# A change to a kernel

A Trainium2 kernel in Tile. Each change is traced through the code before it is run; then its result is given, and at the end why.

## The inputs

From the reference program:

~~~python
D_MODEL = 2048
BATCH = 1
SEQ = 512
DEPTH = 1
CHUNK = 64
Q_BLOCK = 128
D_MIX = D_MODEL
HGRN_WIDTH = D_MIX // 2
HGRN_DK = 128
HGRN_HEADS = HGRN_WIDTH // HGRN_DK
HGRN_DV = HGRN_WIDTH // HGRN_HEADS
FOX_WIDTH = D_MIX - HGRN_WIDTH
FOX_HEAD_DIM = 128
FOX_HEADS = FOX_WIDTH // FOX_HEAD_DIM
D_FF = ((8 * D_MODEL // 3 + 255) // 256) * 256
CONV_WIDTH = 3
EPS = 1e-6
FOX_GATE_BIAS_OFFSET = 2.0
IN_SIZES = (HGRN_HEADS * HGRN_DK, HGRN_HEADS * HGRN_DK, HGRN_WIDTH, HGRN_WIDTH,
            FOX_WIDTH, FOX_WIDTH, FOX_WIDTH, FOX_HEADS)
D_IN = sum(IN_SIZES)
kernel_name = "hymba_hgrn2_fox_convffn_block"
_drawn_inputs = setup_inputs
def setup_inputs(seed: int = 0) -> dict:
    key = jax.random.key(seed)
    ks = jax.random.split(key, 16)
    nrm = lambda k, shape, s: jax.random.normal(k, shape, jnp.float32) * s
    return {
        'x': nrm(ks[0], (BATCH, SEQ, D_MODEL), 1.0),
        'norm1_gain': 1.0 + nrm(ks[1], (DEPTH, D_MODEL), 0.02),
        'w_in': nrm(ks[2], (DEPTH, D_MODEL, D_IN), D_MODEL ** -0.5),
        'hgrn_lb_param': nrm(ks[3], (DEPTH + 1, HGRN_HEADS * HGRN_DK), 0.5),
        'hgrn_norm_gain': 1.0 + nrm(ks[4], (DEPTH, HGRN_DV), 0.02),
        'fox_gate_bias': FOX_GATE_BIAS_OFFSET + nrm(ks[5], (DEPTH, FOX_HEADS), 0.1),
        'w_out': nrm(ks[6], (DEPTH, D_MIX, D_MODEL), D_MIX ** -0.5),
        'norm2_gain': 1.0 + nrm(ks[7], (DEPTH, D_MODEL), 0.02),
        'w_ffn_gate': nrm(ks[8], (DEPTH, D_MODEL, D_FF), D_MODEL ** -0.5),
        'w_ffn_up': nrm(ks[9], (DEPTH, D_MODEL, D_FF), D_MODEL ** -0.5),
        'ffn_conv_w': nrm(ks[10], (DEPTH, CONV_WIDTH, D_FF), CONV_WIDTH ** -0.5),
        'ffn_conv_b': nrm(ks[11], (DEPTH, D_FF), 0.02),
        'w_ffn_down': nrm(ks[12], (DEPTH, D_FF, D_MODEL), D_FF ** -0.5),
        'final_norm_gain': 1.0 + nrm(ks[13], (D_MODEL,), 0.02),
    }
def setup_inputs(seed=0):
    import zlib
    import numpy as np
    out = dict(_drawn_inputs(seed))
    spreads = {}
    factors = {'norm1_gain': 2.73,
     'hgrn_norm_gain': 6.597,
     'fox_gate_bias': 3.868,
     'norm2_gain': 4.107,
     'ffn_conv_b': 6.111,
     'final_norm_gain': 2.776}
    for name, (base, spread) in spreads.items():
        noise = np.random.default_rng([zlib.crc32(name.encode()), seed]).standard_normal(out[name].shape)
        drawn = base * np.exp(spread * noise) if base else spread * noise
        out[name] = __import__('jax').numpy.asarray(drawn.astype(out[name].dtype))
    for name, factor in factors.items():
        out[name] = (out[name] * factor).astype(out[name].dtype)
    return out
~~~

## The kernel

This version passes the check below. Parts that the changes do not touch are left out, as marked.

~~~python
from contextlib import ExitStack
import concourse.bass as bass
import concourse.tile as tile
from concourse import mybir
from concourse._compat import with_exitstack
from concourse.masks import make_identity
F32 = mybir.dt.float32
F32R = mybir.dt.float32r
I32 = mybir.dt.int32
AF = mybir.ActivationFunctionType
ALU = mybir.AluOpType
AX = mybir.AxisListType
P = 128
T = 512
D = 2048
KT = D // P
NH = 8
FF = 5632
NF = FF // P
GF = 11
NG = NF // GF
EPS = 1e-6
SCALE = 128.0**-0.5
NEG = -1.0e30
RAW = 1024
PIECE = 512
NLATE = 4
ND = KT - NLATE
WOPEN = 4
FBW = 40
AHEAD = 2
WARM = 10
NPIECE_A = 72 * KT * P // PIECE
NPIECE_D = NF * KT * P // PIECE
QH = T // 2
KP = KT // 2
FORM = KP * P
LEAD = 2
DMA_SUMS = True
EVEN = 376
EVEN_CM = 24
EVEN_SM = 40
C_G1, C_G2, C_G3 = 0, 16, 32
C_LB = 48
C_HG = 64
C_CW = 65
C_CB = C_CW + 3 * NF
C_FB = C_CB + NF
N_C = C_FB + 1
@with_exitstack
def tile_hymba_block(ctx: ExitStack, tc: tile.TileContext, xT, wst, wgu, wdn, wfb, consts, out, out_t):
    nc = tc.nc
    v, s, pe, gp = nc.vector, nc.scalar, nc.tensor, nc.gpsimd
    pools = {}
    def opened(name, bufs, side="left", **kw):
        cm = tc.tile_pool(name=name, bufs=bufs, side=side, reuse_waits="tile", **kw)
        pools[name] = (cm, cm.__enter__())
        return pools[name][1]
    def closed(*names):
        for name in names:
            pools.pop(name)[0].__exit__(None, None, None)
    cp = opened("cp", 1)
    sm = opened("sm", 2)
    ev = opened("ev", 1)
    ev.tile([P, EVEN_SM], F32, name="even_sm")
    mm = opened("mm", 4, space=bass.MemoryType.PSUM)
    mx = opened("mx", 4, space=bass.MemoryType.PSUM)
    pa = opened("pa", 32)
    wr = opened("wr", 2)
    wp = opened("wp", 4)
    even = opened("even", 1, "right")
    even.tile([P, EVEN], F32, name="even")
    cm = opened("cm", 1, "right")
    cm.tile([P, EVEN_CM], F32, name="even_cm")
    po = opened("po", 34, "right")
    px = opened("px", 16, "right")
    def A(dt=F32):
        return pa.tile([P, T], dt, name="at", tag="a")
    def O(dt=F32, shape=(P, T)):
        return po.tile(list(shape), dt, name="ot", tag="o")
    def X():
        return px.tile([P, T], F32, name="xt", tag="x")
    def MM():
        return mm.tile([P, T], F32, name="mmt", tag="mm")
    def MX():
        return mx.tile([P, T], F32, name="mxt", tag="mx")
    def f32(ap):
        return ap.bitcast(F32)
    con = cp.tile([P, N_C], F32, name="con")
    s.dma_start(out=con, in_=consts)
    ones = cp.tile([P, P], F32, name="ones")
    gp.memset(ones, 1.0)
    lead = sm.tile([P, 1], F32, name="lead")
    s.activation(lead, ones[:, 0:1], AF.Copy)
    warm = MX()
    for _ in range(WARM):
        pe.matmul(warm[:, 0:P], lhsT=ones, rhs=ones, start=True, stop=True)
    ident = cp.tile([P, P], F32, name="ident")
    make_identity(nc, ident)
    onesd = cm.tile([P, P], F32R, name="onesd")
    gp.memset(f32(onesd), 1.0 / P)
    epst = cp.tile([P, 1], F32, name="epst")
    gp.memset(epst, EPS)
    causal = cm.tile([P, P], F32, name="causal")
    gp.memset(causal, 1.0)
    gp.affine_select(out=causal, in_=causal, compare_op=ALU.is_ge, fill=0.0, base=0,
                     pattern=[[1, P]], channel_multiplier=-1)
    cmask = cm.tile([P, P], F32, name="cmask")
    gp.memset(cmask, 0.0)
    gp.affine_select(out=cmask, in_=cmask, compare_op=ALU.is_ge, fill=NEG, base=0,
                     pattern=[[-1, P]], channel_multiplier=1)
    class Stream:
        def __init__(self, src, npiece, wr, wp):
            self.src, self.npiece, self.wr, self.wp = src, npiece, wr, wp
            self.n = 0
            self.made = 0
            self.parts = {}
            self.pool = None
        def make(self):
            piece = self.made
            self.made += 1
            r, roff = divmod(piece * PIECE, RAW)
            if roff == 0:
                self.raw = self.wr.tile([P, RAW], F32, name="raw", tag="raw")
                width = PIECE if r == 0 else RAW
                for c in range(0, RAW, width):
                    nc.sync.dma_start(out=self.raw[:, c:c + width], in_=self.src[r, :, c:c + width])
            if self.pool is None:
                hi = self.wp.tile([P, PIECE], F32R, name="whi", tag="whi")
                lo = self.wp.tile([P, PIECE], F32R, name="wlo", tag="wlo")
            else:
                hi, lo = self.pool(F32R), self.pool(F32R)
            src = self.raw[:, roff:roff + PIECE]
            s.activation(hi, src, AF.Copy)
            v.tensor_tensor(lo, src, f32(hi), op=ALU.subtract)
            self.parts[piece] = (hi, lo)
        def piece(self, ahead):
            piece, off = divmod(self.n * P, PIECE)
            while self.made <= min(piece + ahead, self.npiece - 1):
                self.make()
            self.parts = {p: x for p, x in self.parts.items() if p >= piece}
            return *self.parts[piece], off
        def block(self, ahead=AHEAD):
            hi, lo, off = self.piece(ahead)
            self.n += 1
            return hi[:, off:off + P], lo[:, off:off + P]
        def four(self, ahead=AHEAD):
            hi, lo, _ = self.piece(ahead)
            self.n += 4
            return hi, lo
    ws = Stream(wst, NPIECE_A, wr, wp)
    side = []
    def run(e):
        while e[1] <= 0:
            n = next(e[0], None)
            if n is None:
                side.remove(e)
                break
            e[1] = n
    def start(gen):
        side.append([gen, 0])
        run(side[-1])
    def step():
        for e in list(side):
            e[1] -= 1
            run(e)
    def finish():
        while side:
            step()
    def mms(ps, blocks, hs, first=True, last=True, ts=slice(0, T)):
        n = len(blocks)
        for i, (k, a, b) in enumerate(blocks):
            xh, xl = hs[k]
            pe.matmul(ps, lhsT=a, rhs=xh[:, ts], start=(first and i == 0), stop=False)
            pe.matmul(ps, lhsT=a, rhs=xl[:, ts], start=False, stop=False)
            pe.matmul(ps, lhsT=b, rhs=xh[:, ts], start=False, stop=(last and i == n - 1))
    def unit(ps, ks, hs, first=True, last=True):
        for i, k in enumerate(ks):
            mms(ps, [(k, *ws.block())], hs, first and i == 0, last and i == len(ks) - 1)
            step()
    def split(src, new, scale=None):
        hi, lo = new(F32R), new(F32R)
        if scale is None:
            s.activation(hi, src, AF.Copy)
            v.tensor_tensor(lo, src, f32(hi), op=ALU.subtract)
        else:
            s.activation(hi, src, AF.Copy, scale=scale)
            v.scalar_tensor_tensor(lo, src, scale, f32(hi), op0=ALU.mult, op1=ALU.subtract)
        return hi, lo
    def square_acc(acc, src, first, eng=v):
        if first:
            s.activation(acc, src, AF.Square)
        else:
            sq = sm.tile([P, T], F32, name="sq", tag="sq")
            sq = sq[:, 0:src.shape[1]]
            s.activation(sq, src, AF.Square)
            eng.tensor_tensor(acc, acc, sq, op=ALU.add)
    def rms_stats(accs, put, gap=0):
        n = accs[0].shape[1]
        m = n // P
        if gap:
            yield gap
        st = MX()
        for i in range(m):
            for j, acc in enumerate(accs):
                pe.matmul(st[:, i:i + 1], lhsT=acc[:, i * P:(i + 1) * P], rhs=ones[:, 0:1],
                          start=(j == 0), stop=(j == len(accs) - 1))
        va = sm.tile([P, 4], F32, name="va")[:, 0:m]
        v.tensor_scalar(va, st[:, 0:m], 1.0 / D, EPS, op0=ALU.mult, op1=ALU.add)
        sd = sm.tile([P, 4], F32, name="sd")[:, 0:m]
        s.activation(sd, va, AF.Sqrt)
        r0 = sm.tile([P, 4], F32, name="r0")[:, 0:m]
        v.reciprocal(r0, sd)
        u = sm.tile([P, 4], F32, name="u")[:, 0:m]
        for i in range(m):
            r = r0[:, i:i + 1]
            v.tensor_scalar(u[:, i:i + 1], r, r, va[:, i:i + 1], op0=ALU.mult, op1=ALU.mult)
        v.tensor_scalar(u, u, -0.5, 1.5, op0=ALU.mult, op1=ALU.add)
        dg = sm.tile([P, T], F32, name="dg", tag="sq")[:, 0:n]
        for i in range(m):
            v.tensor_scalar(dg[:, i * P:(i + 1) * P], ident, u[:, i:i + 1], r0[:, i:i + 1],
                            op0=ALU.mult, op1=ALU.mult)
        if gap:
            yield gap
        bc = MX()
        pe.matmul(bc[:, 0:n], lhsT=ones, rhs=dg, start=True, stop=True)
        put(u, r0, bc[:, 0:n])
    hs = []
    acc1 = O()
    def load_x(k):
        xk = X()
        nc.sync.dma_start(out=xk, in_=xT[k * P:(k + 1) * P, :])
        hs.append(split(xk, A, con[:, C_G1 + k:C_G1 + k + 1]))
        return xk
    def v_unit(first=False):
        pss = [MM() for _ in range(4)]
        for k in range(KT):
            if first:
                before(k)
            hi, lo = ws.four(0 if first and k < 8 else AHEAD)
            xh, xl = hs[k]
            for i in range(4):
                ts = slice(i * P, (i + 1) * P)
                pe.matmul(pss[i], lhsT=xh[:, ts], rhs=hi, start=(k == 0), stop=False)
                pe.matmul(pss[i], lhsT=xl[:, ts], rhs=hi, start=False, stop=False)
                pe.matmul(pss[i], lhsT=xh[:, ts], rhs=lo, start=False, stop=(k == KT - 1))
                step()
            if first:
                after(k)
        return pss
    def v_out(pss):
        vt = []
        for i in range(4):
            t = X()
            if i % 2 == 0:
                s.activation(t, pss[i], AF.Copy, scale=rt1[:, i:i + 1])
            else:
                v.tensor_scalar_mul(t, pss[i], rt1[:, i:i + 1])
            vt.append(t)
        return vt
    def v_out_split(pss):
        vt = []
        for i in range(3):
            hi = px.tile([P, T], F32R, name="xt", tag="x")
            s.activation(hi, pss[i], AF.Copy, scale=rt1[:, i:i + 1])
            lo = px.tile([P, T], F32R, name="xt", tag="x")
            v.scalar_tensor_tensor(lo, pss[i], rt1[:, i:i + 1], f32(hi), op0=ALU.mult, op1=ALU.subtract)
            vt.append((hi, lo))
        t = X()
        v.tensor_scalar_mul(t, pss[3], rt1[:, 3:4])
        vt.append(t)
        return vt
    rt1 = cp.tile([P, 4], F32, name="rt1")
    R = cp.tile([P, T], F32, name="R", tag="R")
    def put1(u, r0, bc):
        v.tensor_tensor(rt1, u, r0, op=ALU.mult)
        s.activation(R, bc, AF.Copy)
    def before(k):
        for j in range(max(2 * k - 1, 0), min(2 * k + 1, KT)):
            xs.append(load_x(j))
        if k == 12:
            start(rms_stats([acc1], put1, 7))
    def after(k):
        for j in range(max(2 * k - 8, 0), min(2 * k - 6, KT)):
            square_acc(acc1, xs[j], j == 0, gp)
    xs = []
    vts = v_out(v_unit(True))
    lbp = con[:, C_LB:C_LB + 16].rearrange("p (r h) -> p r h", r=2)
    lmx = cp.tile([P, NH], F32, name="lmx")
    v.tensor_tensor(lmx, lbp[:, 0, :], lbp[:, 1, :], op=ALU.max)
    le = cp.tile([P, 2, NH], F32, name="le")
    for r in range(2):
        v.tensor_tensor(le[:, r, :], lbp[:, r, :], lmx, op=ALU.subtract)
    s.activation(le, le, AF.Exp)
    v.tensor_tensor(lmx, le[:, 0, :], le[:, 1, :], op=ALU.add)
    v.reciprocal(lmx, lmx)
    lb = cp.tile([P, NH], F32, name="lb")
    v.tensor_tensor(lb, le[:, 0, :], lmx, op=ALU.mult)
    lc = cp.tile([P, NH], F32, name="lc")
    v.tensor_tensor(lc, le[:, 1, :], lmx, op=ALU.mult)
    nlc = cp.tile([P, NH], F32, name="nlc")
    v.tensor_scalar_mul(nlc, lc, -1.0)
    fst = O()
    gp.memset(fst, 0.0)
    scl = {}
    for nm in ("qm", "qi", "km", "ke"):
        scl[nm] = [cm.tile([P, 4, 2], F32, name=f"s{nm}{b}") for b in range(2)]
        for b in range(2):
            gp.memset(scl[nm][b], 1.0)
    oo = {}
    def until(st, name):
        while name not in st:
            yield 1
    def project(st, name):
        ps = MM()
        unit(ps, range(KT), hs)
        st[name] = ps
    def hgrn_mix(h, vt, st):
        hd = h % 4
        vs = slice(hd * P, (hd + 1) * P)
        yield from until(st, "z")
        z = O()
        v.tensor_tensor(z, st["z"], R, op=ALU.mult)
# ... lines 324 to 336 left out
        ev = e.rearrange("p (c b t) -> p c b t", b=2, t=64)
# ... lines 338 to 344 left out
        v.tensor_tensor(z, z, ei, op=ALU.mult)
        def scaled(src, sc):
            t = O()
            v.tensor_tensor(t.rearrange("p (c b t) -> p c b t", b=2, t=64),
                            src.rearrange("p (c b t) -> p c b t", b=2, t=64),
                            sc.unsqueeze(3).broadcast_to([P, 4, 2, 64]), op=ALU.mult)
            return t
# ... lines 352 to 359 left out
        at = O()
# ... lines 361 to 377 left out
        for n, ts in ((P, slice(64, P)), (64, slice(0, 64))):
# ... lines 379 to 383 left out
        S = O()
# ... lines 385 to 397 left out
        parts = split(osq, O)
# ... lines 399 to 411 left out
    def hgrn_gate(st):
        yield from until(st, "g")
        g = O()
        v.tensor_tensor(g, st["g"], R, op=ALU.mult)
        sg = O()
        s.activation(sg, g, AF.Sigmoid)
        v.tensor_tensor(g, g, sg, op=ALU.mult)
        st["gate"] = g
    def hgrn(h, vt):
        st = {}
        start(hgrn_gate(st))
        start(hgrn_mix(h, vt, st))
        for name in "zqg":
            project(st, name)
    sel = cm.tile([FBW, NH], F32R, name="sel")
    cq = cm.tile([P, 4, NH], F32, name="cq")
    wfs, c2 = [], []
    def gate_weights():
        gp.memset(f32(sel), 0.0)
        s.activation(sel[0:NH], ident[0:NH, 0:NH], AF.Copy)
        s.activation(sel[32:FBW], ident[32:FBW, 32:FBW], AF.Copy)
        for i in range(2):
            raw = sm.tile([P, 8, NH], F32, name="wf")
            gp.dma_start(out=raw, in_=wfb[:, 8 * i:8 * i + 8])
            wf = O(F32R, (P, 8, FBW))
            gp.memset(f32(wf), 0.0)
            s.activation(wf[:, :, 0:NH], raw, AF.Copy)
            v.tensor_tensor(wf[:, :, 32:FBW], raw, f32(wf[:, :, 0:NH]), op=ALU.subtract)
            wfs.append(wf)
    def O8():
        return O(F32, (NH, T))
# ... lines 443 to 464 left out
        s2 = O8()
        v.tensor_tensor(s2, ex, ex, op=ALU.mult)
# ... lines 467 to 491 left out
    def gates():
        pf = MM()
        for k in range(KT):
            for i in range(2):
                pe.matmul(pf[0:FBW], lhsT=wfs[k // 8][:, k % 8], rhs=hs[k][i],
                          start=(k == 0 and i == 0), stop=(k == KT - 1 and i == 1))
        start(gates_mix(pf))
# ... lines 499 to 506 left out
    def fox_mix(h, vt, st):
# ... lines 508 to 523 left out
        last = sm.tile([P, P], F32, name="last")
        def scores(i):
# ... lines 526 to 535 left out
            nm = sm.tile([P, 1], F32, name="nm")
            v.reduce_max(nm, t[:, 0:n], axis=AX.X, negate=True)
            rs = sm.tile([P, 1], F32, name="rs")
# ... lines 539 to 556 left out
        ts = []
# ... lines 558 to 562 left out
        yield 7
        turn(3, ts[3])
        yield 5
        pout = MX()
        for j in range(3):
            hi, lo = vt[j]
            mms(pout[:, j * P:T], [(0, hi[:, vs], lo[:, vs])], [pts[j]], first=(j == 0), last=False,
                ts=slice(j * P, T))
        pe.matmul(pout[:, 3 * P:T], lhsT=vt[3][:, vs], rhs=last, start=False, stop=True)
        o = O()
        s.activation(o, pout, AF.Copy)
        oo[NH + h] = o
    def fox(h, vt):
        st = {}
        start(fox_mix(h, vt, st))
        for name in "kq":
            project(st, name)
    for half in range(2):
        vts = v_out_split(v_unit())
        for h in range(4 * half, 4 * half + 4):
            fox(h, vts)
    dr = opened("dr", 1, space=bass.MemoryType.DRAM)
    x1d = dr.tile([KT, P, T], F32, name="x1d")
    actd = dr.tile([NF, 2, P, T], F32, name="actd")
    os_ = {}
    pss = [MM() for _ in range(WOPEN)]
    for ps in pss:
        for k in range(KT - 1):
            if k not in os_:
                os_[k] = split(oo[k], A)
            unit(ps, [k], os_, first=(k == 0), last=False)
    finish()
    os_[KT - 1] = split(oo[KT - 1], A)
    closed("px", "po", "cm")
    tt = opened("tt", 1, "right")
    xr = opened("xr", 1, "right")
    NAMES = ("b11", "n2", "b21", "t3", "n1", "n4", "b22")
    forms = {n: [] for n in NAMES}
    acc2 = tt.tile([P, T], F32, name="acc2")
    def form_tiles(pool, name, j):
        return [pool.tile([P, QH], F32R, name=f"{name}{c}{j}") for c in "hl"]
    early = {(n, j): form_tiles(tt, n, j) for n in NAMES for j in range(KP - 1)}
    def form(name, j, src):
        hi, lo = early[name, j] if j < KP - 1 else form_tiles(tl, name, j)
        s.activation(hi, src, AF.Copy)
        v.tensor_tensor(lo, src, f32(hi), op=ALU.subtract)
        forms[name].append((hi, lo))
    def pair_forms(j, ha, hb):
        b11, b12, b21, b22 = ha[:, 0:QH], ha[:, QH:T], hb[:, 0:QH], hb[:, QH:T]
        def temp():
            return xr.tile([P, QH], F32, name="tq", tag="tq", bufs=2)
        form("b11", j, b11)
        n1, n2 = temp(), temp()
        v.tensor_tensor(n1, b11, b12, op=ALU.subtract)
        v.scalar_tensor_tensor(n2, n1, -1.0, b22, op0=ALU.mult, op1=ALU.subtract)
        form("n1", j, n1)
        form("n2", j, n2)
        form("b21", j, b21)
        v.tensor_tensor(n2, n2, b21, op=ALU.add)
        form("n4", j, n2)
        t3 = temp()
        v.tensor_tensor(t3, b22, b12, op=ALU.subtract)
        form("t3", j, t3)
        form("b22", j, b22)
    hg = []
    def x1_out(d, ps):
        t = xr.tile([P, T], F32, name="xr", tag="xr")
        gp.dma_start(out=t, in_=xT[d * P:(d + 1) * P, :])
        v.tensor_tensor(t, t, ps, op=ALU.add)
        nc.sync.dma_start(out=x1d[d], in_=t)
        square_acc(acc2, t, d == 0)
        g = xr.tile([P, T], F32, name="hg", tag="hg", bufs=2)
        s.activation(g, t, AF.Copy, scale=con[:, C_G2 + d:C_G2 + d + 1])
        hg.append(g)
        if d % 2 and d < KT - 1:
            pair_forms(d // 2, hg[d - 1], hg[d])
    for d, ps in enumerate(pss):
        unit(ps, [KT - 1], os_, first=False)
        x1_out(d, ps)
    for d in range(WOPEN, KT):
        ps = MM()
        unit(ps, range(KT), os_)
        x1_out(d, ps)
    closed("wp", "wr", "pa")
    wf = opened("wf", 8)
    tl = opened("tl", 1)
    pair_forms(KP - 1, hg[-2], hg[-1])
    closed("xr")
    R2 = cp.tile([P, T], F32, name="R2", tag="R")
    nR2 = tl.tile([P, T], F32, name="nR2")
    def put2(u, r0, bc):
        s.activation(R2, bc, AF.Copy)
        s.activation(nR2, bc, AF.Copy, scale=-1.0)
    start(rms_stats([acc2], put2, 5))
    wh = opened("wh", LEAD + 2)
    gt = opened("gt", 1)
    ORDER = ("a11", "s2", "a12", "s3", "s1", "a22", "s4")
    raw = {}
    def W():
        return wf.tile([P, FORM], F32, name="wq", tag="wq")
    def load(f, name, q, q2=None):
        t = raw[f, name] = W()
        nc.sync.dma_start(out=t, in_=wgu[f, q])
        if q2 is not None:
            gp.dma_start(out=t, in_=wgu[f, q2], accum_op=ALU.add)
    def loads(f):
        if DMA_SUMS:
            load(f, "s1", 0, 1)
            load(f, "a11", 2)
            load(f, "s3", 0, 2)
            load(f, "a12", 3)
            load(f, "a22", 1)
        else:
            load(f, "a21", 0)
            load(f, "a22", 1)
            load(f, "a11", 2)
            load(f, "a12", 3)
    def add(f, name, x, y, into=None):
        t = raw[f, name] = W() if into is None else into
        v.tensor_tensor(t, raw[f, x], raw[f, y], op=ALU.add)
    def sums(f):
        if not DMA_SUMS:
            add(f, "s1", "a21", "a22")
            add(f, "s3", "a21", "a11", raw[f, "a21"])
        add(f, "s2", "s1", "a11")
    ready = {}
    def prepare(g):
        f, i = divmod(g, 7)
        if f >= NF:
            return
        if i == 0:
            sums(f)
            if f + 1 < NF:
                loads(f + 1)
        name = ORDER[i]
        if name == "s2":
            add(f, "s4", "s2", "a12")
        t = raw.pop((f, name))
        hi = wh.tile([P, FORM], F32R, name="fhi", tag="fhi")
        lo = wh.tile([P, FORM], F32R, name="flo", tag="flo")
        s.activation(hi, t, AF.Copy)
        v.tensor_tensor(lo, t, f32(hi), op=ALU.subtract)
        ready[g] = (hi, lo)
    def product(g, ps, first=True):
        prepare(g + LEAD)
        hi, lo = ready.pop(g)
        rhs = forms[NAMES[g % 7]]
        for j in range(KP):
            a, b = hi[:, j * P:(j + 1) * P], lo[:, j * P:(j + 1) * P]
            th, tl = rhs[j]
            kw = {"skip_group_check": not first}
            pe.matmul(ps, lhsT=a, rhs=th, start=(first and j == 0), stop=False, **kw)
            pe.matmul(ps, lhsT=a, rhs=tl, start=False, stop=False, **kw)
            pe.matmul(ps, lhsT=b, rhs=th, start=False, stop=(j == KP - 1), **kw)
            step()
    def half(pool):
        return pool.tile([P, QH], F32, name="pq", tag="mm" if pool is mm else "mx")
    def G(name, shape=(P, T), dt=F32):
        return gt.tile(list(shape), dt, name=name, tag=name)
    def glu(f):
        cw = con[:, C_CW + 3 * f:C_CW + 3 * f + 3]
        g = 7 * f
        L, H = slice(0, QH), slice(QH, T)
        x, y, z, w = half(mm), half(mx), half(mm), half(mx)
        p1, u2, u3 = (G(n, (P, QH)) for n in ("p1", "u2", "u3"))
        a, uu = G("a"), G("uu")
        product(g, x)
        s.activation(p1, x, AF.Copy)
        product(g + 1, y)
        v.tensor_tensor(u2, p1, y, op=ALU.add)
        product(g + 2, x, first=False)
        s.activation(a[:, L], x, AF.Copy)
        product(g + 3, y, first=False)
        v.tensor_tensor(u3, p1, y, op=ALU.add)
        product(g + 4, z)
        v.tensor_tensor(uu[:, H], u3, z, op=ALU.add)
        product(g + 5, w)
        v.tensor_tensor(uu[:, L], u3, w, op=ALU.subtract)
        product(g + 6, z, first=False)
        v.tensor_tensor(a[:, H], u2, z, op=ALU.add)
        v.tensor_tensor(a, a, R2, op=ALU.mult)
        t = G("t")
        s.activation(t, a, AF.Identity, scale=cw[:, 2:3], bias=con[:, C_CB + f:C_CB + f + 1])
        v.scalar_tensor_tensor(t[:, 1:T], a[:, 0:T - 1], cw[:, 1:2], t[:, 1:T], op0=ALU.mult, op1=ALU.add)
        v.scalar_tensor_tensor(t[:, 2:T], a[:, 0:T - 2], cw[:, 0:1], t[:, 2:T], op0=ALU.mult, op1=ALU.add)
        v.tensor_tensor(uu, uu, nR2, op=ALU.mult)
        s.activation(t, t, AF.Silu)
        v.tensor_tensor(uu, uu, t, op=ALU.mult)
        hi, lo = G("ah", dt=F32R), G("al", dt=F32R)
        s.activation(hi, uu, AF.Copy)
        v.tensor_tensor(lo, uu, f32(hi), op=ALU.subtract)
        for i, part in enumerate((hi, lo)):
            nc.sync.dma_start(out=actd[f, i], in_=f32(part))
    loads(0)
    for g in range(LEAD):
        prepare(g)
    for f in range(NF):
        glu(f)
    closed("gt", "wh", "tl", "wf", "tt")
    wr = opened("wr", 3)
    wp = opened("wp", 4)
    pq = opened("pq", 50, "right")
    py = opened("py", 22, "right")
    ws = Stream(wdn, NPIECE_D, wr, wp)
    def Q(dt=F32):
        return pq.tile([P, T], dt, name="qt", tag="q")
    def O():
        return py.tile([P, T], F32, name="ot", tag="o")
    def A():
        return py.tile([P, T], F32, name="yt", tag="y", bufs=9)
    X = O
    def acts_of(f):
        parts = (Q(F32R), Q(F32R))
        for i, part in enumerate(parts):
            gp.dma_start(out=f32(part), in_=actd[f, i])
        return parts
    acts = [acts_of(f) for f in range(GF)]
    x1 = []
    for d in range(KT):
        t = X()
        gp.dma_start(out=t, in_=x1d[d])
        x1.append(t)
    for g in range(NG - 1):
        nxt = []
        for d in range(KT):
            ps = MX()
            unit(ps, range(GF), acts)
            v.tensor_tensor(x1[d], x1[d], ps, op=ALU.add)
            if d < GF:
                nxt.append(acts_of((g + 1) * GF + d))
        acts = nxt
    x1t, g3 = [], O()
    def turn_late():
        dg = sm.tile([P, T], F32, name="dg", tag="sq")
        for j in range(NLATE):
            v.tensor_scalar_mul(dg[:, j * P:(j + 1) * P], ident, con[:, C_G3 + ND + j:C_G3 + ND + j + 1])
        for i in range(4):
# ... lines 800 to 802 left out
            t = O()
            s.activation(t, pt, AF.Copy)
            x1t.append(t)
            yield 3
        pg = MX()
        pe.matmul(pg, lhsT=ones, rhs=dg, start=True, stop=True)
        s.activation(g3, pg, AF.Copy)
    start(turn_late())
    acc3 = O()
    for d in range(ND):
        ps = MX()
# ... lines 814 to 819 left out
    part = sm.tile([P, 4], F32, name="part")
    def sums3():
        yield 5
        st = MX()
        for i in range(4):
            pe.matmul(st[:, i:i + 1], lhsT=acc3[:, i * P:(i + 1) * P], rhs=ones[:, 0:1], start=True, stop=True)
        v.tensor_scalar(part, st[:, 0:4], 1.0 / D, EPS, op0=ALU.mult, op1=ALU.add)
    def gained(i):
        ys = {}
        for d in range(0, ND, 4):
            ys[d] = A().rearrange("p (j t) -> p j t", j=4)
            for j in range(4):
                s.activation(ys[d][:, j], x1[d + j][:, i * P:(i + 1) * P], AF.Copy,
                             scale=con[:, C_G3 + d + j:C_G3 + d + j + 1])
        return ys
    def norm(i, ps, ys, gap):
        ts = slice(i * P, (i + 1) * P)
        z = x1t[i]
        v.tensor_tensor(z, z, ps, op=ALU.add)
        sq = A()
        va, sd, r, u = (sm.tile([P, 1], F32, name=n, tag=n) for n in ("va", "sd", "r0", "u"))
        s.activation(sq, z, AF.Square, accum_out=va)
        v.tensor_scalar(va, va, 1.0 / D, part[:, i:i + 1], op0=ALU.mult, op1=ALU.add)
        s.activation(sd, va, AF.Sqrt)
        v.reciprocal(r, sd)
        v.tensor_scalar(u, r, r, va, op0=ALU.mult, op1=ALU.mult)
        v.tensor_scalar(u, u, -0.5, 1.5, op0=ALU.mult, op1=ALU.add)
        dg = sm.tile([P, P], F32, name="dg", tag="sq")
        v.tensor_scalar(dg, ident, u, r, op0=ALU.mult, op1=ALU.mult)
        v.tensor_tensor(u, u, r, op=ALU.mult)
        v.scalar_tensor_tensor(z, z, u, g3, op0=ALU.mult, op1=ALU.mult)
        nc.sync.dma_start(out=out_t[ts, :], in_=z)
        if gap:
            yield gap
        bc = MX()[:, 0:P]
        pe.matmul(bc, lhsT=ones, rhs=dg, start=True, stop=True)
        for d, y in ys.items():
            v.tensor_tensor(y, y, bc.unsqueeze(1).broadcast_to([P, 4, P]), op=ALU.mult)
            nc.sync.dma_start(out=out[d * P:(d + 4) * P, ts].rearrange("(j p) t -> p j t", p=P), in_=y)
    start(sums3())
    for i in range(4):
        ys = gained(i)
        ps = MX()
        for k, (hi, lo) in enumerate(late):
            xh, xl = (x[:, i * P:(i + 1) * P] for x in acts[k])
            pe.matmul(ps, lhsT=xh, rhs=hi, start=(k == 0), stop=False)
            pe.matmul(ps, lhsT=xl, rhs=hi, start=False, stop=False)
            pe.matmul(ps, lhsT=xh, rhs=lo, start=False, stop=(k == GF - 1))
            step()
        start(norm(i, ps, ys, 6 if i < 3 else 0))
    finish()
    closed("py", "pq", "wp", "wr", "even", "dr", "mx", "mm", "ev", "sm", "cp")
def _weights(w_in, w_out, w_gate, w_up, w_down):
    import numpy as np
    def cols(w, c0, n):
        return w[:, c0:c0 + n].reshape(-1, P, n).transpose(1, 0, 2).reshape(P, -1)
    W = 1024
    parts = []
    for half in range(2):
        parts.append(cols(w_in, 2 * W + half * 512, 512))
        for h in range(4 * half, 4 * half + 4):
            parts += [cols(w_in, c * W + h * P, P) for c in (1, 0, 3)]
    for half in range(2):
        parts.append(cols(w_in, 6 * W + half * 512, 512))
        for h in range(4 * half, 4 * half + 4):
            parts += [cols(w_in, c * W + h * P, P) for c in (5, 4)]
    last = D - P
    parts += [cols(w_out[:last], d * P, P) for d in range(WOPEN)]
    parts += [cols(w_out[last:], d * P, P) for d in range(WOPEN)]
    parts += [cols(w_out, d * P, P) for d in range(WOPEN, KT)]
    head, parts = parts, []
    for g in range(NG):
        rows = w_down[g * GF * P:(g + 1) * GF * P]
        nd = KT if g + 1 < NG else ND
        parts += [cols(rows, d * P, P) for d in range(nd)]
        parts += [cols(rows, nd * P, D - nd * P)] if nd < KT else []
    def rows_of(parts):
        n = sum(p.shape[1] for p in parts) // RAW
        flat = np.concatenate(parts, axis=1)
        return np.ascontiguousarray(flat.reshape(P, n, RAW).transpose(1, 0, 2))
    wgu = np.stack([w.reshape(KP, 2, P, NF, P).transpose(3, 1, 2, 0, 4) for w in (w_up, w_gate)], axis=1)
    return rows_of(head), np.ascontiguousarray(wgu.reshape(NF, 4, P, FORM)), rows_of(parts)
def kernel(**inputs):
    import numpy as np
    import concourse.bacc as bacc
    from concourse.bass_utils import run_bass_kernel_spmd
    a = {k: np.asarray(x) for k, x in inputs.items()}
    w_in = a["w_in"][0]
    wst, wgu, wdn = _weights(w_in, a["w_out"][0], a["w_ffn_gate"][0], a["w_ffn_up"][0], a["w_ffn_down"][0])
    arrays = {
        "xT": np.ascontiguousarray(a["x"][0].T),
        "wst": wst, "wgu": wgu, "wdn": wdn,
        "wfb": np.ascontiguousarray(w_in[:, 7168:7176].reshape(KT, P, NH).transpose(1, 0, 2)),
    }
    con = np.zeros((P, N_C), np.float32)
    con[:, C_G1:C_G1 + 16] = a["norm1_gain"][0].reshape(KT, P).T
    con[:, C_G2:C_G2 + 16] = a["norm2_gain"][0].reshape(KT, P).T
    con[:, C_G3:C_G3 + 16] = a["final_norm_gain"].reshape(KT, P).T
    con[:, C_LB:C_LB + 16] = a["hgrn_lb_param"].reshape(2, NH, P).transpose(2, 0, 1).reshape(P, 16)
    con[:, C_HG] = a["hgrn_norm_gain"][0]
    con[:, C_CW:C_CW + 3 * NF] = a["ffn_conv_w"][0].reshape(3, NF, P).transpose(2, 1, 0).reshape(P, 3 * NF)
    con[:, C_CB:C_CB + NF] = a["ffn_conv_b"][0].reshape(NF, P).T
    con[0:NH, C_FB] = a["fox_gate_bias"][0]
    arrays["consts"] = con
    nc = bacc.Bacc("TRN2", target_bir_lowering=False, num_devices=1)
    aps = [nc.dram_tensor(n, arrays[n].shape, F32, kind="ExternalInput").ap() for n in ("xT", "wst", "wgu", "wdn", "wfb", "consts")]
    y = nc.dram_tensor("yT", (ND * P, T), F32, kind="ExternalOutput").ap()
    yt = nc.dram_tensor("y", (T, NLATE * P), F32, kind="ExternalOutput").ap()
# ... lines 928 to 932 left out
~~~

## The check

Each version is built for the chip and then run in the instruction-level simulator with its race detector on. The run must end, and the outputs must be finite and agree with the reference within bounds. A version can fail by a data race, a semaphore race, a deadlock, NaN or inf, wrong values, a read of memory that it has not written, or a refusal by the build. The simulator fills memory that was never written with NaN and refuses most reads of bytes that still belong to an earlier tile. Tile gives a tile its slot at its first write; tiles of one tag take their slots in the order in which the code first writes them, while other ready work may be reordered; a deadlock over slots is found when the kernel is built.

## Change 1, to the kernel above

~~~diff
--- before.py
+++ after.py
@@ -1,4 +1,4 @@
-from contextlib import ExitStack
+from contextlib import ExitStack, nullcontext
 import concourse.bass as bass
 import concourse.tile as tile
 from concourse import mybir
@@ -23,6 +23,7 @@
 SCALE = 128.0**-0.5
 NEG = -1.0e30
 RAW = 1024
+LASTK = (4, 5, 3, 6, 0, 1, 7, 2, 8, 9, 10, 11, 12, 13, 14, 15)
 PIECE = 512
 NLATE = 4
 ND = KT - NLATE
@@ -36,7 +37,7 @@
 KP = KT // 2
 FORM = KP * P
 LEAD = 2
-DMA_SUMS = True
+SHIFT = 16
 EVEN = 376
 EVEN_CM = 24
 EVEN_SM = 40
@@ -59,6 +60,8 @@
     def closed(*names):
         for name in names:
             pools.pop(name)[0].__exit__(None, None, None)
+    def shifted(n):
+        opened("sh", 1).tile([P, n], F32, name="shift")
     cp = opened("cp", 1)
     sm = opened("sm", 2)
     ev = opened("ev", 1)
@@ -131,8 +134,8 @@
             else:
                 hi, lo = self.pool(F32R), self.pool(F32R)
             src = self.raw[:, roff:roff + PIECE]
-            s.activation(hi, src, AF.Copy)
-            v.tensor_tensor(lo, src, f32(hi), op=ALU.subtract)
+            queue_ends[:] = [s.activation(hi, src, AF.Copy),
+                             v.tensor_tensor(lo, src, f32(hi), op=ALU.subtract)]
             self.parts[piece] = (hi, lo)
         def piece(self, ahead):
             piece, off = divmod(self.n * P, PIECE)
@@ -148,6 +151,7 @@
             hi, lo, _ = self.piece(ahead)
             self.n += 4
             return hi, lo
+    queue_ends = []
     ws = Stream(wst, NPIECE_A, wr, wp)
     side = []
     def run(e):
@@ -167,13 +171,14 @@
     def finish():
         while side:
             step()
+    last_mm = []
     def mms(ps, blocks, hs, first=True, last=True, ts=slice(0, T)):
         n = len(blocks)
         for i, (k, a, b) in enumerate(blocks):
             xh, xl = hs[k]
             pe.matmul(ps, lhsT=a, rhs=xh[:, ts], start=(first and i == 0), stop=False)
             pe.matmul(ps, lhsT=a, rhs=xl[:, ts], start=False, stop=False)
-            pe.matmul(ps, lhsT=b, rhs=xh[:, ts], start=False, stop=(last and i == n - 1))
+            last_mm[:] = [pe.matmul(ps, lhsT=b, rhs=xh[:, ts], start=False, stop=(last and i == n - 1))]
     def unit(ps, ks, hs, first=True, last=True):
         for i, k in enumerate(ks):
             mms(ps, [(k, *ws.block())], hs, first and i == 0, last and i == len(ks) - 1)
@@ -195,16 +200,16 @@
             sq = sq[:, 0:src.shape[1]]
             s.activation(sq, src, AF.Square)
             eng.tensor_tensor(acc, acc, sq, op=ALU.add)
-    def rms_stats(accs, put, gap=0):
+    def rms_stats(accs, put, gap, behind=False):
         n = accs[0].shape[1]
         m = n // P
-        if gap:
-            yield gap
+        yield gap
         st = MX()
-        for i in range(m):
-            for j, acc in enumerate(accs):
-                pe.matmul(st[:, i:i + 1], lhsT=acc[:, i * P:(i + 1) * P], rhs=ones[:, 0:1],
-                          start=(j == 0), stop=(j == len(accs) - 1))
+        with tc.issue_after(last_mm[0].ins) if behind else nullcontext():
+            for i in range(m):
+                for j, acc in enumerate(accs):
+                    pe.matmul(st[:, i:i + 1], lhsT=acc[:, i * P:(i + 1) * P], rhs=ones[:, 0:1],
+                              start=(j == 0), stop=(j == len(accs) - 1))
         va = sm.tile([P, 4], F32, name="va")[:, 0:m]
         v.tensor_scalar(va, st[:, 0:m], 1.0 / D, EPS, op0=ALU.mult, op1=ALU.add)
         sd = sm.tile([P, 4], F32, name="sd")[:, 0:m]
@@ -220,8 +225,7 @@
         for i in range(m):
             v.tensor_scalar(dg[:, i * P:(i + 1) * P], ident, u[:, i:i + 1], r0[:, i:i + 1],
                             op0=ALU.mult, op1=ALU.mult)
-        if gap:
-            yield gap
+        yield min(gap, 8)
         bc = MX()
         pe.matmul(bc[:, 0:n], lhsT=ones, rhs=dg, start=True, stop=True)
         put(u, r0, bc[:, 0:n])
@@ -281,8 +285,11 @@
         if k == 12:
             start(rms_stats([acc1], put1, 7))
     def after(k):
-        for j in range(max(2 * k - 8, 0), min(2 * k - 6, KT)):
-            square_acc(acc1, xs[j], j == 0, gp)
+        js = range(16 * (k - 5) // 7, 16 * (k - 4) // 7) if 5 <= k < 12 else []
+        if js:
+            with tc.issue_after(queue_ends[0].ins), tc.issue_after(queue_ends[1].ins):
+                for j in js:
+                    square_acc(acc1, xs[j], j == 0)
     xs = []
     vts = v_out(v_unit(True))
     lbp = con[:, C_LB:C_LB + 16].rearrange("p (r h) -> p r h", r=2)
@@ -596,34 +603,38 @@
     closed("px", "po", "cm")
     tt = opened("tt", 1, "right")
     xr = opened("xr", 1, "right")
-    NAMES = ("b11", "n2", "b21", "t3", "n1", "n4", "b22")
+    NAMES = ("b11", "n1", "b21", "n2", "b22", "n4", "t3")
     forms = {n: [] for n in NAMES}
     acc2 = tt.tile([P, T], F32, name="acc2")
     def form_tiles(pool, name, j):
         return [pool.tile([P, QH], F32R, name=f"{name}{c}{j}") for c in "hl"]
-    early = {(n, j): form_tiles(tt, n, j) for n in NAMES for j in range(KP - 1)}
+    early = {(n, j): form_tiles(tt, n, j) for n in NAMES[::-1] for j in range(KP - 1)[::-1]}
     def form(name, j, src):
         hi, lo = early[name, j] if j < KP - 1 else form_tiles(tl, name, j)
         s.activation(hi, src, AF.Copy)
         v.tensor_tensor(lo, src, f32(hi), op=ALU.subtract)
         forms[name].append((hi, lo))
-    def pair_forms(j, ha, hb):
-        b11, b12, b21, b22 = ha[:, 0:QH], ha[:, QH:T], hb[:, 0:QH], hb[:, QH:T]
-        def temp():
-            return xr.tile([P, QH], F32, name="tq", tag="tq", bufs=2)
+    def temp():
+        return xr.tile([P, QH], F32, name="tq", tag="tq", bufs=2)
+    def first_forms(j, ha):
+        b11, b12 = ha[:, 0:QH], ha[:, QH:T]
         form("b11", j, b11)
-        n1, n2 = temp(), temp()
+        n1 = temp()
         v.tensor_tensor(n1, b11, b12, op=ALU.subtract)
+        form("n1", j, n1)
+        return n1
+    def other_forms(j, ha, hb, n1):
+        b12, b21, b22 = ha[:, QH:T], hb[:, 0:QH], hb[:, QH:T]
+        form("b21", j, b21)
+        n2 = temp()
         v.scalar_tensor_tensor(n2, n1, -1.0, b22, op0=ALU.mult, op1=ALU.subtract)
-        form("n1", j, n1)
         form("n2", j, n2)
-        form("b21", j, b21)
+        form("b22", j, b22)
         v.tensor_tensor(n2, n2, b21, op=ALU.add)
         form("n4", j, n2)
         t3 = temp()
         v.tensor_tensor(t3, b22, b12, op=ALU.subtract)
         form("t3", j, t3)
-        form("b22", j, b22)
     hg = []
     def x1_out(d, ps):
         t = xr.tile([P, T], F32, name="xr", tag="xr")
@@ -634,75 +645,79 @@
         g = xr.tile([P, T], F32, name="hg", tag="hg", bufs=2)
         s.activation(g, t, AF.Copy, scale=con[:, C_G2 + d:C_G2 + d + 1])
         hg.append(g)
-        if d % 2 and d < KT - 1:
-            pair_forms(d // 2, hg[d - 1], hg[d])
+        if d == KT - 2:
+            return
+        if d == KT - 1:
+            other_forms(KP - 1, hg[-2], hg[-1], n1_last)
+        elif d % 2:
+            other_forms(d // 2, hg[d - 1], hg[d], first_forms(d // 2, hg[d - 1]))
     for d, ps in enumerate(pss):
         unit(ps, [KT - 1], os_, first=False)
         x1_out(d, ps)
     for d in range(WOPEN, KT):
         ps = MM()
-        unit(ps, range(KT), os_)
-        x1_out(d, ps)
+        unit(ps, range(KT) if d < KT - 1 else LASTK, os_)
+        if d < KT - 1:
+            x1_out(d, ps)
     closed("wp", "wr", "pa")
-    wf = opened("wf", 8)
     tl = opened("tl", 1)
-    pair_forms(KP - 1, hg[-2], hg[-1])
-    closed("xr")
+    n1_last = first_forms(KP - 1, hg[-1])
     R2 = cp.tile([P, T], F32, name="R2", tag="R")
     nR2 = tl.tile([P, T], F32, name="nR2")
     def put2(u, r0, bc):
         s.activation(R2, bc, AF.Copy)
         s.activation(nR2, bc, AF.Copy, scale=-1.0)
-    start(rms_stats([acc2], put2, 5))
+    wf = opened("wf", 8)
+    shifted(SHIFT)
     wh = opened("wh", LEAD + 2)
-    gt = opened("gt", 1)
-    ORDER = ("a11", "s2", "a12", "s3", "s1", "a22", "s4")
+    ORDER = ("a11", "s1", "a12", "s2", "s4", "a22", "s3")
     raw = {}
     def W():
         return wf.tile([P, FORM], F32, name="wq", tag="wq")
     def load(f, name, q, q2=None):
-        t = raw[f, name] = W()
+        if (f, name) not in raw:
+            raw[f, name] = W()
+        t = raw[f, name]
         nc.sync.dma_start(out=t, in_=wgu[f, q])
         if q2 is not None:
             gp.dma_start(out=t, in_=wgu[f, q2], accum_op=ALU.add)
     def loads(f):
-        if DMA_SUMS:
+        if f == 0:
+            raw[f, "s3"] = W()
+            load(f, "a11", 2)
+            load(f, "s1", 0)
+            load(f, "a22", 1)
+            load(f, "a12", 3)
+            load(f, "s3", 0, 2)
+        else:
+            load(f, "a11", 2)
             load(f, "s1", 0, 1)
-            load(f, "a11", 2)
-            load(f, "s3", 0, 2)
             load(f, "a12", 3)
             load(f, "a22", 1)
-        else:
-            load(f, "a21", 0)
-            load(f, "a22", 1)
-            load(f, "a11", 2)
-            load(f, "a12", 3)
-    def add(f, name, x, y, into=None):
-        t = raw[f, name] = W() if into is None else into
-        v.tensor_tensor(t, raw[f, x], raw[f, y], op=ALU.add)
-    def sums(f):
-        if not DMA_SUMS:
-            add(f, "s1", "a21", "a22")
-            add(f, "s3", "a21", "a11", raw[f, "a21"])
-        add(f, "s2", "s1", "a11")
+            load(f, "s3", 0, 2)
+    def add(f, name, into, y):
+        t = raw[f, name] = raw.pop((f, into))
+        v.tensor_tensor(t, t, raw[f, y], op=ALU.add)
     ready = {}
     def prepare(g):
         f, i = divmod(g, 7)
-        if f >= NF:
+        if f >= NF or g in ready:
             return
-        if i == 0:
-            sums(f)
-            if f + 1 < NF:
-                loads(f + 1)
+        if i == 0 and f + 1 < NF:
+            loads(f + 1)
         name = ORDER[i]
-        if name == "s2":
-            add(f, "s4", "s2", "a12")
-        t = raw.pop((f, name))
+        if (f, name) == (0, "s1"):
+            v.tensor_tensor(raw[f, name], raw[f, name], raw[f, "a22"], op=ALU.add)
+        t = raw[f, name]
         hi = wh.tile([P, FORM], F32R, name="fhi", tag="fhi")
         lo = wh.tile([P, FORM], F32R, name="flo", tag="flo")
         s.activation(hi, t, AF.Copy)
         v.tensor_tensor(lo, t, f32(hi), op=ALU.subtract)
         ready[g] = (hi, lo)
+        if name == "s1":
+            add(f, "s2", "a11", "s1")
+        if name == "s2":
+            add(f, "s4", "s2", "a12")
     def product(g, ps, first=True):
         prepare(g + LEAD)
         hi, lo = ready.pop(g)
@@ -713,7 +728,7 @@
             kw = {"skip_group_check": not first}
             pe.matmul(ps, lhsT=a, rhs=th, start=(first and j == 0), stop=False, **kw)
             pe.matmul(ps, lhsT=a, rhs=tl, start=False, stop=False, **kw)
-            pe.matmul(ps, lhsT=b, rhs=th, start=False, stop=(j == KP - 1), **kw)
+            last_mm[:] = [pe.matmul(ps, lhsT=b, rhs=th, start=False, stop=(j == KP - 1), **kw)]
             step()
     def half(pool):
         return pool.tile([P, QH], F32, name="pq", tag="mm" if pool is mm else "mx")
@@ -724,22 +739,23 @@
         g = 7 * f
         L, H = slice(0, QH), slice(QH, T)
         x, y, z, w = half(mm), half(mx), half(mm), half(mx)
-        p1, u2, u3 = (G(n, (P, QH)) for n in ("p1", "u2", "u3"))
+        p1, p5, u2, u3 = (G(n, (P, QH)) for n in ("p1", "p5", "u2", "u3"))
         a, uu = G("a"), G("uu")
         product(g, x)
         s.activation(p1, x, AF.Copy)
-        product(g + 1, y)
-        v.tensor_tensor(u2, p1, y, op=ALU.add)
+        product(g + 1, z)
+        s.activation(p5, z, AF.Copy)
         product(g + 2, x, first=False)
         s.activation(a[:, L], x, AF.Copy)
-        product(g + 3, y, first=False)
+        product(g + 3, y)
+        v.tensor_tensor(u2, p1, y, op=ALU.add)
+        product(g + 4, z, first=False)
+        v.tensor_tensor(a[:, H], u2, z, op=ALU.add)
+        product(g + 5, w)
+        product(g + 6, y, first=False)
         v.tensor_tensor(u3, p1, y, op=ALU.add)
-        product(g + 4, z)
-        v.tensor_tensor(uu[:, H], u3, z, op=ALU.add)
-        product(g + 5, w)
+        v.tensor_tensor(uu[:, H], u3, p5, op=ALU.add)
         v.tensor_tensor(uu[:, L], u3, w, op=ALU.subtract)
-        product(g + 6, z, first=False)
-        v.tensor_tensor(a[:, H], u2, z, op=ALU.add)
         v.tensor_tensor(a, a, R2, op=ALU.mult)
         t = G("t")
         s.activation(t, a, AF.Identity, scale=cw[:, 2:3], bias=con[:, C_CB + f:C_CB + f + 1])
@@ -756,9 +772,14 @@
     loads(0)
     for g in range(LEAD):
         prepare(g)
+    x1_out(KT - 1, ps)
+    closed("xr")
+    gt = opened("gt", 1)
+    start(rms_stats([acc2], put2, 4 * KP, behind=True))
     for f in range(NF):
         glu(f)
-    closed("gt", "wh", "tl", "wf", "tt")
+    closed("gt", "wh", "sh", "wf", "tl", "tt")
+    yp = opened("yp", 8)
     wr = opened("wr", 3)
     wp = opened("wp", 4)
     pq = opened("pq", 50, "right")
@@ -769,7 +790,7 @@
     def O():
         return py.tile([P, T], F32, name="ot", tag="o")
     def A():
-        return py.tile([P, T], F32, name="yt", tag="y", bufs=9)
+        return yp.tile([P, T], F32, name="yt", tag="y")
     X = O
     def acts_of(f):
         parts = (Q(F32R), Q(F32R))
@@ -868,7 +889,7 @@
             step()
         start(norm(i, ps, ys, 6 if i < 3 else 0))
     finish()
-    closed("py", "pq", "wp", "wr", "even", "dr", "mx", "mm", "ev", "sm", "cp")
+    closed("py", "pq", "wp", "wr", "yp", "even", "dr", "mx", "mm", "ev", "sm", "cp")
 def _weights(w_in, w_out, w_gate, w_up, w_down):
     import numpy as np
     def cols(w, c0, n):
@@ -886,7 +907,9 @@
     last = D - P
     parts += [cols(w_out[:last], d * P, P) for d in range(WOPEN)]
     parts += [cols(w_out[last:], d * P, P) for d in range(WOPEN)]
-    parts += [cols(w_out, d * P, P) for d in range(WOPEN, KT)]
+    parts += [cols(w_out, d * P, P) for d in range(WOPEN, KT - 1)]
+    order = np.concatenate([np.arange(k * P, (k + 1) * P) for k in LASTK])
+    parts.append(cols(w_out[order], last, P))
     head, parts = parts, []
     for g in range(NG):
         rows = w_down[g * GF * P:(g + 1) * GF * P]
~~~

### Trace

1. The hunks in order.
 - Import: `nullcontext`. `LASTK` is added. `DMA_SUMS` is dropped for `SHIFT = 16`. `shifted` opens a pool `sh` with one tile of 64 bytes.
 - `Stream.make` keeps its two instructions in `queue_ends`; `mms` and `product` keep the last matmul in `last_mm`.
 - `rms_stats`: `gap` is required, there is an optional `issue_after`, and the second gap is `min(gap, 8)`.
 - `after(k)`: squares at k = 5..11, with the additions on Vector.
 - `NAMES`, `ORDER`, the forms split in two functions, and d = 15 delayed to after `prepare(0)` and `prepare(1)`.
 - Pools: `tl`, `wf`, `sh`, `wh`, then `xr` closed, then `gt`. Tag `wq` has 8 slots.
 - `loads`, `add`, `prepare`: sums are made in place.
 - `glu`: new order of seven products and a tile `p5`.
 - Last phase: tag `y` moves to pool `yp` with 8 slots. Host: the last column block has its rows permuted.

2. `queue_ends` and `after`. For k = 5 the range is 16·0//7 = 0 to 16//7 = 2. Then the bounds are 4, 6, 9, 11, 13 and, at k = 11, 112//7 = 16. All of 0..15 occur once. At k = 5 `before` has loaded x up to index 9, and from k = 8 all 16. `start(rms_stats([acc1], put1, 7))` comes in `before(12)`, after the last square at k = 11. The first, j = 0, writes `acc1` whole. `queue_ends` was filled at k = 0 by `ws.four(0)`. Each `issue_after` edge goes from an instruction traced earlier to a later one on the same engine, so these edges alone form no cycle. Tag `sq` has two slots and each `sq` is read by the next instruction.

3. `rms_stats` calls. The printed ones pass 7 and `4 * KP` = 32. With 32, `run` sets the count at start; each product has 8 steps, so the statistics matmuls are traced after the last matmul of product 3. `last_mm[0]` is that matmul, set before `step()`. The second yield is 8, so `put2` runs at the end of product 4. `R2` is first read in `v.tensor_tensor(a, a, R2, ...)` after product 6, and `nR2` later. Both are written before they are read.

4. PSUM. `st` and `bc` take tag `mx` beside `y` and `w`. At most y, w and one of st/bc of this f are in use, plus remains of none earlier: 4 slots suffice. Tag `mm` holds x and z, and ps of d = 15, whose reader is traced before product 0.

5. Algebra. `wgu` quarters are 0 = up even (a21), 1 = up odd (a22), 2 = gate even (a11), 3 = gate odd (a12). New pairs: a11·b11, s1·n1, a12·b21, s2·n2, s4·b22, a22·n4, s3·t3. The old pairs are the same set. With n1 = b11−b12, n2 = −n1−b22, s2 = s1+a11 and s4 = s2+a12, the sum a11b11 + s2n2 + s1n1 + s4b22 reduces to a11b12 + a12b22, the right gate half. `a[:, H]` = u2 + z, with z holding s1n1 + s4b22: right. `uu[:, H]` = p1 + (s2n2 + s3t3) + p5, and `p5` is copied before product 4 adds to z. `uu[:, L]` = u3 − w. Both match the old sums.

6. Accumulation over a reopened group. Product 1 starts z and product 4 adds with `start=False`; y starts in product 3 and is extended in 6. The Trainium skill's PSUM page says that, transposes of 1- or 2-byte elements apart, only a `first_mm` matmul to the same bank and quadrant clears the written bits. Tiles are padded to a bank, so the `start=True` of `w`, `st` or `bc` is in another bank. The sums survive.

7. In-place sums. prepare(0) reads a11. prepare(1) for f = 0 first forms s1 = a21 + a22 on Vector, since `load(f, "s1", 0)` brought quarter 0 alone; for f ≥ 1 the second DMA adds quarter 1. Then `add(f, "s2", "a11", "s1")` turns a11's tile into s2, after a11's hi/lo have been traced. prepare(3) reads s2, then adds a12 to give s4. prepare(4), (5), (6) read s4, a22, s3. No key is popped too soon. The accumulating DMA follows its plain DMA on the same tile, a dependency that Tile tracks.

8. Slots of `wq`. Each f has five tiles. `loads(f+1)` at prepare(7f) asks for five more with three free. The fourth (a22) waits for s1(f), released in prepare(7f+1). The fifth (s3) waits for a12(f), released by the s4 addition in prepare(7f+3). Neither release needs a new `wq` tile, because the sums are in place. The old code also needed new tiles for s2 and s4 here, so the pressure is lower.

9. Does the waiting s3(1) hold up the late `x1_out(15)`? Its `gp.dma_start(out=t, in_=xT...)` is traced after the accumulate of s3(1) on the same queue, and that accumulate waits for prepare(3), traced after x1_out. If every engine's queue were strictly ordered in code order, this would be a cycle. The xT load is ready by itself: another tag, whose d = 14 tile has finished. Ready work may be ordered ahead of work with no slot, so the cycle is not forced. The same holds for the `x1d` store behind s3(1) on sync. This remains a risk that the build would show.

10. Forms. `first_forms(7, hg[-1])` runs with hg 14, since `x1_out(15)` has not run. In `x1_out(15)`, `hg[-2]` and `hg[-1]` are 14 and 15, in two slots. Tag `tq`: n1_last, n2, t3; t3 takes n1's slot after n2 has been computed. Lists are appended in order j = 0..7, and product 0 is traced after. `xr` is closed after that. `acc2` receives d = 15 before `start`.

11. Late tiles of `tl` are made once `wf` and `wh` are open above it. Is that allowed? `sm` and `cp` gain tags such as `rt1` in the passing code after later pools open, so sizes are not frozen then. Closing runs gt, wh, sh, wf, tl on the left, and xr before tt on the right: last in, first out.

12. Space in the `glu` phase, per partition. tt 98·1024 + 2048 = 102400; even 1504; wf 32768; tl 14·1024 + 2048 = 16384; sh 64; wh 4·2·4096 = 32768; gt 4·1024 + 5·2048 = 14336. Sum 200224. Printed cp 4320, sm 2·3072 = 6144, ev 160: total 210848 of about 212,800. About 2,000 bytes remain for tiles in lines left out. Before, about 3,100 remained (gt without `p5`, no `sh`). Those lines cannot be read, so this is narrow but not shown to break. While `xr` (8192) is open beside `wf` and `wh`, `gt` is not, which is smaller.

13. Where gt overlaps xr: the gap is about 16 KiB and xr is its upper 8 KiB, so p1 to a lie below it and the end of uu, t, ah, al meet it. They are written after product 6, long after x1_out(15) can end.

14. `LASTK` is a permutation of 0..15. The host emits `w_out[order]` for the last column block; `unit` pairs block i with `LASTK[i]`. The block count is unchanged.

15. `yp`: ys(i) 3, sq(i) 1, ys(i+1) 3 make 7 of 8 slots; ys(i) is freed at step 6 of the next 11. Space falls by one tile.

16. Weighing. No wrong value, unwritten read or race was found. The riskiest new access is the late `x1_out(KT - 1, ps)` behind the slot-starved load of s3(1); it closes on the xT load being ready on its own tag. The second is the small room of about 2,000 bytes. The forecast is a pass, with deadlock at build as the leading alternative.

Verdict before the run: it passes the check (chance of passing: 79 in 100).

### Result

The version passed the check. It also gave the right result on a Trainium2 chip.

## Why change 1 passed

A near version deadlocked:

~~~text
DeadlockException: Deadlock detected!
Tile wq_7574 (needed by I-7575, InstDMACopy from kernel.py::681) is waiting for a slot of tag 'wq' (without tag= or offset=, a tile's tag is its name) of pool 'wf' (bufs=8); all of that tag's slots are held by wq_7556, wq_7557, wq_7559, wq_7561, wq_7563, wq_7567, wq_7569, wq_7572.
If the tiles on a line above must be live at the same time, raise bufs= for their tag or give some of them another tag.
  line 951, in kernel: with tile.TileContext(nc) as tc:
~~~

From that version to this one:

~~~diff
--- before.py
+++ after.py
@@ -226,5 +226,5 @@
             v.tensor_scalar(dg[:, i * P:(i + 1) * P], ident, u[:, i:i + 1], r0[:, i:i + 1],
                             op0=ALU.mult, op1=ALU.mult)
-        yield gap
+        yield min(gap, 8)
         bc = MX()
         pe.matmul(bc[:, 0:n], lhsT=ones, rhs=dg, start=True, stop=True)
@@ -696,7 +696,7 @@
             load(f, "a22", 1)
             load(f, "s3", 0, 2)
-    def add(f, name, x, y):
-        t = raw[f, name] = W()
-        v.tensor_tensor(t, raw[f, x], raw[f, y], op=ALU.add)
+    def add(f, name, into, y):
+        t = raw[f, name] = raw.pop((f, into))
+        v.tensor_tensor(t, t, raw[f, y], op=ALU.add)
     ready = {}
     def prepare(g):
@@ -709,8 +709,4 @@
         if (f, name) == (0, "s1"):
             v.tensor_tensor(raw[f, name], raw[f, name], raw[f, "a22"], op=ALU.add)
-        if name == "s1":
-            add(f, "s2", "s1", "a11")
-        if name == "s2":
-            add(f, "s4", "s2", "a12")
         t = raw[f, name]
         hi = wh.tile([P, FORM], F32R, name="fhi", tag="fhi")
@@ -719,4 +715,8 @@
         v.tensor_tensor(lo, t, f32(hi), op=ALU.subtract)
         ready[g] = (hi, lo)
+        if name == "s1":
+            add(f, "s2", "a11", "s1")
+        if name == "s2":
+            add(f, "s4", "s2", "a12")
     def product(g, ps, first=True):
         prepare(g + LEAD)
~~~

The easiest place to break is the `wq` tag: 8 slots, five tiles per f, and `loads(f + 1)` issued in `prepare(7f)`. For f = 0, five tiles are held and three of `loads(1)` fill the rest. The fourth, a22(1), must wait for a slot.

In this version `raw.pop((f, into))` builds s2 inside a11's tile and s4 inside s2's. The line `add(f, "s2", "a11", "s1")` is the last reader of s1(0), so its slot goes to a22(1). `add(f, "s4", "s2", "a12")` frees a12(0) for s3(1). Neither addition asks for a slot.

The near version used `t = raw[f, name] = W()`. Its s2(0) tile is first written after a22(1) and s3(1) in the code, and tiles of one tag take slots in that order. s1(0), a11(0) and a12(0) could only be released once that addition ran, and the other holders are read by splits whose `fhi` and `flo` tiles come after those of s2(0) in first-write order, so the wait closes on itself.

The message fits: wq_7556, 7557, 7559, 7561 and 7563 are likely the tiles of f = 0. wq_7567, 7569 and 7572 are likely a11, s1 and a12 of f = 1, and wq_7574, needed by a DMA, a22 of f = 1. The slot-order rule is the stated rule of Tile; the full slots come from the message, the cycle from the code.

The trace in hindsight. The forecast was right. Step 8 decided it: three free slots, a22 waiting on s1(f), s3 on a12(f), and "Neither release needs a new `wq` tile, because the sums are in place". The near version's message stops at exactly that fourth tile.

Step 2 is false in "loaded x up to index 9": `before(5)` runs to `2 * k + 1` exclusive, so index 10 is loaded.

The result settles step 9's doubt whether the late `x1_out(KT - 1, ps)` is blocked by the starved s3(1) load, which rested on a guess about the ordering. It also settles that the left-out lines and the roughly 2,000 bytes of step 12 leave enough room. Step 16 ranked step 9 as the riskiest access, while the near run shows the danger at the slots of step 8.

To carry over. When prefetch loads and derived sums share one tag, list the tiles in first-write order and check that the first load without a slot can be freed by work that needs no later tile of that tag.
